# A change to a kernel

A Trainium2 kernel in raw Bass. Each change is traced through the code before it is run; then its result is given, and at the end why.

## The inputs

From the reference program:

~~~python
D_MODEL = 1024
BATCH = 1
SEQ = 512
DEPTH = 2
MEM_LEN = 256
EPS = 1e-6
N_EVEN = (DEPTH + 1) // 2
N_ODD = DEPTH // 2
HEAD_DIM = 64
SWA_Q_HEADS = (D_MODEL // 2) // HEAD_DIM
SWA_KV_HEADS = SWA_Q_HEADS // 4
WINDOW = 128
SWA_Q_COLS = SWA_Q_HEADS * HEAD_DIM
SWA_KV_COLS = SWA_KV_HEADS * HEAD_DIM
SWA_COLS = SWA_Q_COLS + 2 * SWA_KV_COLS
RWKV_HEADS = (D_MODEL // 2) // HEAD_DIM
RWKV_WIDTH = RWKV_HEADS * HEAD_DIM
RWKV_DECAY_RANK = 64
RWKV_A_RANK = 64
RWKV_GATE_RANK = 128
RWKV_COLS = 3 * RWKV_WIDTH + RWKV_DECAY_RANK + RWKV_A_RANK + RWKV_GATE_RANK
RWKV_LN_EPS = 64e-5
EVEN_IN_COLS = SWA_COLS + RWKV_COLS
EVEN_MIX_WIDTH = SWA_Q_COLS + RWKV_WIDTH
GLA_HEADS = 4
GLA_KEY_WIDTH = D_MODEL // 2
GLA_VAL_WIDTH = D_MODEL
GLA_DK = GLA_KEY_WIDTH // GLA_HEADS
GLA_DV = GLA_VAL_WIDTH // GLA_HEADS
GLA_GATE_RANK = 16
GLA_GATE_NORM = 16.0
GLA_CHUNK = 64
ODD_IN_COLS = 2 * GLA_KEY_WIDTH + 2 * GLA_VAL_WIDTH + GLA_GATE_RANK
XA_HEADS = 4
XA_HEAD_DIM = 128
~~~

The reference program's inputs, by name, type and shape:

~~~text
x: float32 [1, 512, 1024]
mem: float32 [1, 256, 1024]
norm_mix: float32 [2, 1024]
norm_xattn: float32 [2, 1024]
norm_moe: float32 [2, 1024]
norm_final: float32 [1024]
ev_w_in: float32 [1, 1024, 2560]
ev_sinks: float32 [1, 8]
ev_mu: float32 [1, 1792]
ev_w0: float32 [1, 512]
ev_w2: float32 [1, 64, 512]
ev_a0: float32 [1, 512]
ev_a2: float32 [1, 64, 512]
ev_g2: float32 [1, 128, 512]
ev_k_k: float32 [1, 512]
ev_k_a: float32 [1, 512]
ev_r_k: float32 [1, 8, 64]
ev_lnx_w: float32 [1, 512]
ev_lnx_b: float32 [1, 512]
ev_w_out: float32 [1, 1024, 1024]
od_w_in: float32 [1, 1024, 3088]
od_gate_up: float32 [1, 16, 512]
od_gate_b: float32 [1, 512]
od_onorm: float32 [1, 256]
od_w_out: float32 [1, 1024, 1024]
mem_norm: float32 [1024]
mem_wk: float32 [1024, 512]
mem_wv: float32 [1024, 512]
xa_wq: float32 [2, 1024, 512]
xa_wo: float32 [2, 512, 1024]
moe_w_group: float32 [2, 1024, 4]
moe_b_group: float32 [2, 4]
moe_w_expert: float32 [2, 1024, 32]
moe_b_expert: float32 [2, 32]
moe_w1: float32 [2, 32, 1024, 512]
moe_w3: float32 [2, 32, 1024, 512]
moe_w2: float32 [2, 32, 512, 1024]
~~~

## The kernel

This version passes the check below. Parts that the changes do not touch are left out, as marked.

~~~python
from contextlib import ExitStack
import concourse.bass as bass
from concourse import mybir
from concourse.alu_op_type import AluOpType as ALU
F32 = mybir.dt.float32
I32 = mybir.dt.int32
U32 = mybir.dt.uint32
ACT = mybir.ActivationFunctionType
AX = mybir.AxisListType
P = 128
SEQ, D, MEM = 512, 1024, 256
KD = D // P
TT = SEQ // P
MT = MEM // P
HD = 64
CH = 128
# ... lines 17 to 40 left out
LOADS = [("ev_kvx", 0), ("ev_q", 2), ("ev_k", 1), ("ev_r", 2), ("ev_v", 0), ("ev_o0", 1), ("ev_o1", 0),
# ... lines 42 to 46 left out
DONE = {"ev_kvx": ("proj_done", 8), "ev_q": ("proj_done", 6), "ev_k": ("proj_done", 12), "ev_r": ("post_v", 2),
        "ev_v": ("proj_done", 20), "ev_o0": ("res_done", 4), "ev_o1": ("res_done", 8),
        "xk": ("proj_done", 24), "xv": ("proj_done", 30), "xq0": ("proj_done", 28), "xo0": ("res_done", 16),
        "od_q": ("proj_done", 34), "od_k": ("proj_done", 38), "od_v0": ("proj_done", 42), "od_v1": ("proj_done", 46),
        "od_gd": ("proj_done", 47), "od_og0": ("proj_done", 55), "od_og1": ("proj_done", 59),
        "od_o0": ("res_done", 24), "od_o1": ("res_done", 24), "xq1": ("proj_done", 63), "xo1": ("res_done", 32)}
# ... lines 53 to 59 stand in the diff
GATE_AT = (16, 17, 19, 20)
LORA_BANK = (2, 3, 4, 5, 6, 7, 2, 3)
SCORES = [(1, 0), (1, 1), (0, 0), (0, 1)]
TURN_BANK = (0, 2, 3, 0)
def use_of(name):
    slot, loaded, former = dict(LOADS)[name], 0, None
    for n, sl in LOADS:
        if sl == slot:
# ... lines 68 to 71 left out
class Steps:
    def __init__(self, eng, sem):
        self.eng, self.sem, self.n, self.base = eng, sem, 0, 0
    def did(self, ins):
        ins.then_inc(self.sem, 1)
        self.n += 1
    def settle(self):
        self.eng.wait_ge(self.sem, self.base + self.n)
# ... lines 80 to 91 left out
def trunk(nc, a, hrows, out):
    with ExitStack() as ctx:
        KB = 1024
        cursor = [16512]
        def sb(name, shape, dt=F32, at=None):
            size = 4
            for n in shape[1:]:
                size *= n
            if at is None:
                at = cursor[0]
                cursor[0] += -(-size // 32) * 32
            return nc.alloc_sbuf_tensor_at(name, shape, dt, offset=at, align_bytes=4)
        XT = sb("XT", [P, KD, SEQ])
        HT_AT = cursor[0]
        HT = sb("HT", [P, KD, SEQ])
        RING = cursor[0]
        W = [sb(f"W{i}", [P, 4096]) for i in range(6)]
        W8 = [w[:, :].rearrange("p (k n) -> p k n", k=8) for w in W]
        W4 = [w[:, :].rearrange("p (k n) -> p k n", k=4) for w in W]
        WORK = cursor[0]
        cursor[0] += 72 * KB
        ident = sb("ident", [P, P])
        ones = sb("ones", [P, P])
        pair = sb("pair", [P, P])
        tri = sb("tri", [P, 2, P])
# ... lines 117 to 121 left out
        cst = sb("cst", [P, 2])
        small = sb("small", [P, 10, 8])
        assert cursor[0] <= nc.sbuf_usable_end, cursor[0]
        rs = sb("rs", [P, SEQ], at=WORK + 62 * KB)
        def col(name, k):
            c = PARAMS[name][0] + k
            return par[:, c:c + 1]
# ... lines 129 to 148 left out
        AR = sb("AR", [P, 4, 2, CH], at=S3)
        BT = sb("BT", [P, 4, CH], at=S3 + 4 * KB)
        KT = sb("KT", [P, 4, CH], at=S3 + 6 * KB)
# ... lines 152 to 167 left out
        VC = sb("VC", [P, 4, CH], at=WORK + 68 * KB)
# ... lines 169 to 188 left out
        gq = sb("gq", [P, 4, SEQ], at=WORK)
        gk = sb("gk", [P, 4, SEQ], at=WORK + 8 * KB)
        gv = sb("gv", [P, TT, D], at=WORK + 16 * KB)
        gl = sb("gl", [P, 4, SEQ], at=WORK + 32 * KB)
        og = sb("og", [P, KD, SEQ], at=WORK + 40 * KB)
        gup = sb("gup", [16, SEQ], at=WORK + 56 * KB)
        gdT = sb("gdT", [16, SEQ], at=WORK + 58 * KB)
# ... lines 196 to 204 left out
        gat = sb("gat", [P, 4, CH], at=S3 + 46 * KB)
# ... lines 206 to 208 left out
        mkT = sb("mkT", [P, 4, MEM], at=WORK + 64 * KB)
        mv = sb("mv", [P, MT, 512], at=WORK + 68 * KB)
        xsq = sb("xsq", [P, KD, SEQ], at=WORK + 24 * KB)
# ... lines 212 to 221 stand in the diff
        desc = sb("desc", [P, NG], at=WORK + 2 * KB + 64)
        idc = sb("idc", [P, 1], I32, at=WORK + 2 * KB + 96)
        wr = sb("wr", [P, KD, NR], at=WORK + 4 * KB)
        hk = sb("hk", [P, TT, D], at=WORK + 8 * KB)
        sqm = sb("sqm", [P, 4, SEQ], at=WORK + 24 * KB)
        LT = sb("LT", [P, SEQ], at=WORK + 62 * KB)
        mroot = small[:, 9, 0:4]
        mrs = small[:, 9, 4:8]
# ... lines 230 to 241 left out
        gate, eid = tab("gate", [P, TT, 2]), tab("eid", [P, TT, 2])
# ... lines 243 to 255 left out
        xg = sb("xg", [P, D], at=M3)
        xgT = sb("xgT", [P, KD, P], at=M3 + 4 * KB)
        ysb = sb("ysb", [P, D], at=M3 + 8 * KB)
        hs = [sb(f"hs{b}", [P, FF], at=M3 + 12 * KB + 2 * KB * b) for b in range(2)]
# ... lines 260 to 271 stand in the diff
            "iv_tl", "iv_tr", "iv_u", "iv_ul", "iv_v", "iv_x", "akv_done", "akv_in", "wt_done", "wt_in", "u_done", "u_in",
            "og_in", "g_cs", "g_exp", "g_scaled", "g_turned", "g_tok", "g_mat", "g_masked", "g_y", "g_sq", "g_sum", "g_ln", "g_rs",
# ... lines 274 to 278 left out
            "xg_in", "spread_in", "added", "add_in", "gb_step", "go",
# ... lines 280 to 285 left out
        def _(sp):
# ... lines 287 to 303 left out
            for h, name in enumerate(("ev_o0", "ev_o1")):
                w = a["ev_w_out"][0][:, 512 * h:512 * h + 512]
                dst = W8[dict(LOADS)[name]]
# ... lines 307 to 309 left out
            def load(name):
                slot, _, former = use_of(name)
                if former:
                    sp.wait_ge(s[former[0]], former[1])
                for dst, src in sources[name]:
                    if len(dst.shape) == 3 and len(src.shape) == 2:
                        src = src.rearrange("(k p) n -> p k n", p=P)
# ... lines 317 to 373 left out
            dst = out[0].rearrange("(t p) d -> t p d", p=P)
# ... lines 375 to 379 left out
        def _(pool):
# ... lines 381 to 467 left out
            def add_squares(i, squares, width=SEQ):
                acc = squares[:, 0, :]
                for k in range(1, SQUARES_ADDED[i]):
                    pool.wait_ge(s["sq_ready"], KD * (i - 1) + k + 1)
                    ins = g.tensor_tensor(acc, acc, squares[:, k, :], ALU.add)
                    if k + 1 < SQUARES_ADDED[i]:
                        st.then(ins)
                ins.then_inc(s["sq_added"], 1)
# ... lines 476 to 516 left out
            even()
            add_squares(1, memN, MEM)
# ... lines 519 to 530 stand in the diff
            sc = nc.scalar
            n = {"proj": 0, "norm": 1, "xt": 8}
            act.sem_inc(s["ck_y_in"], 1)
            act.sem_inc(s["y_in"], 1)
            act.dma_start(prow[0:16, :], a["norm_mix"].rearrange("a b -> (a b)").rearrange("(r p) -> r p", p=P)).then_inc(s["gain_in"], 16)
            for t in range(TT):
                act.wait_ge(x_in[t], 16)
                st.did(sc.activation(HT[:, 2 * t:2 * t + 2, :], xin[:, t, :].rearrange("p (k n) -> p k n", k=2), ACT.Square,
# ... lines 539 to 541 left out
            sc.activation(xrs, xss, ACT.Sqrt, bias=cst[:, 0:1], scale=1.0 / D).then_inc(s["row_root"], 1)
            for name, (c0, k) in PARAMS.items():
                if name == "norm_mix":
                    continue
                src = a[name]
                while len(src.shape) > 1:
                    src = src.rearrange({2: "a b -> (a b)", 3: "a b c -> (a b c)"}[len(src.shape)])
                act.dma_start(prow[c0:c0 + k, :], src.rearrange("(r p) -> r p", p=P)).then_inc(s["par_in"], 16)
# ... lines 550 to 553 left out
                act.dma_start(brow[0:1, o + NG:o + NR], a["moe_b_expert"][L:L + 1, :]).then_inc(s["brow_in"], 16)
# ... lines 555 to 570 stand in the diff
                    st.then(ins)
                else:
                    ins.then_inc(sem, 1)
                    act.wait_ge(sem, value)
                return sc.activation(dst, dst, ACT.Exp, scale=-0.5)
            def take(dst, src=None, last=True, func=ACT.Copy, **k):
                act.wait_ge(s["proj_done"], n["proj"] + 1)
                if src is None:
                    src = ps[:, n["proj"] % 2, :]
                ins = sc.activation(dst, src, func, **k)
                if last:
                    ins.then_inc(s["proj_taken"], 1)
                    n["proj"] += 1
            def even():
                act.wait_ge(s["consts"], 1)
                def swa_exp(b):
# ... lines 587 to 589 left out
                    sc.activation(ses, ses, ACT.Exp).then_inc(s["sm_exp"], 1)
                def swa_pt(b):
                    act.wait_ge(s["sm_turned"], b + 1)
                    sc.activation(spT[:, :].rearrange("p (b n) -> p b n", b=4), ps[:, 4:8, :], ACT.Copy).then_inc(s["sm_pt"], 1)
                def swa_out(b):
                    act.wait_ge(s["sm_pv"], b + 1)
                    sc.activation(SO[:, :, b * P:b * P + P], ps[:, 2, :].rearrange("p (j q) -> p j q", j=4), ACT.Copy).then_inc(s["sm_out"], 1)
                tiles = [X2[:, 0, :], X2[:, 1, :]] + [t[:, j, :] for t in (Kt, Rt, Vt) for j in range(4)]
# ... lines 598 to 603 left out
                def lora_tile(i):
                    j, r = i // 2, i % 2
                    act.wait_ge(s["lora_done"], i + 1)
                    sc.activation((SGt, At)[r][:, j, :], ps[:, LORA_BANK[i], :], ACT.Sigmoid,
                                  bias=col("ev_w0", 4 * r + j)).then_inc(s["lora_taken"], 1)
# ... lines 609 to 674 left out
                for c in range(NCH):
                    for k in range(4):
                        turned(c, k)
                    for i, (q, r) in enumerate(SCORES):
                        act.wait_ge(s["ck_kmat"], 4 * c + i + 1)
                        sc.activation(MK[:, 2 * q:2 * q + 2, r, :, :].rearrange("p j x t -> p j (x t)"),
                                      ps[:, 4 + 2 * q + r, :].rearrange("p (j n) -> p j n", j=2), ACT.Copy).then_inc(s["ck_kraw"], 1)
                    for l in range(1, LEVELS):
                        for r in range(2):
                            act.wait_ge(s["iv_u"], c * (2 * LEVELS - 2) + (2 * l + r - 1))
                            sc.activation(UL[r][:, :, :].rearrange("p j t -> p (j t)"), ps[:, r, :], ACT.Copy).then_inc(s["iv_ul"], 1)
                        if l == 2:
                            act.wait_ge(s["akv_done"], c + 1)
                            sc.activation(AKV[:, :], ps[:, 3, :], ACT.Copy).then_inc(s["akv_in"], 1)
# ... lines 689 to 691 left out
                    sc.activation(WT[:, :, :].rearrange("p j t -> p (j t)"), ps[:, 2, :], ACT.Copy).then_inc(s["wt_in"], 1)
                    act.wait_ge(s["u_done"], c + 1)
                    sc.activation(Us[:, :, :, :].rearrange("p j r v -> p (j r v)"), ps[:, 0, :], ACT.Copy).then_inc(s["u_in"], 1)
                    act.wait_ge(s["ck_y"], c + 1)
                    sc.activation(HT[:, 4:8, c * CH:c * CH + CH], ps[:, 3, :].rearrange("p (j t) -> p j t", j=4),
                                  ACT.Copy).then_inc(s["ck_y_in"], 1)
                act.wait_ge(s["post_v"], 1)
                sc.activation(KKt[:, :, :], HT[:, 4:8, :], ACT.Square).then_inc(s["post_a"], 1)
                act.wait_ge(s["post_p"], 2)
                inverse_root(At[:, :, :], ps[:, 4:8, :], HD, 1).then_inc(s["post_a"], 1)
# ... lines 702 to 704 left out
                for q in range(4):
                    st.then(sc.activation(memT[:, 2 * q:2 * q + 2, :], ps[:, MEM_BANK[q], :].rearrange("p (k t) -> p k t", k=2), ACT.Copy))
# ... lines 707 to 718 stand in the diff
                    for t in range(TT):
                        q = 4 * (h % 2) + t
                        ins = sc.activation(xp[:, h % 2, t, :], ps[:, 4 + 2 * (h % 2) + t // 2, MEM * (t % 2):MEM * (t % 2) + MEM], ACT.Exp,
                                            bias=snm[:, q:q + 1], scale=P ** -0.5, accum_out=sden[:, q:q + 1])
                    ins.then_inc(s["sm_exp"], 1)
# ... lines 724 to 740 stand in the diff
                    take(mv[:, 1, :])
                take_turned(3)
                for h in range(4):
                    act.wait_ge(s["sm_pv"], 4 + 4 * L + h + 1)
# ... lines 745 to 759 stand in the diff
                st.then(sc.activation(ge[:, :, :], gl[:, :, :], ACT.Abs))
                st.then(sc.activation(ge[:, :, :], ge[:, :, :], ACT.Exp, scale=-1.0))
                sc.activation(ge[:, :, :], ge[:, :, :], ACT.Ln, bias=1.0).then_inc(s["pre_a"], 1)
                def take_keys(c):
# ... lines 764 to 777 stand in the diff
                    sc.activation(gsq[:, :, :], y, ACT.Square).then_inc(s["g_sq"], 1)
                    sc.activation(HT[:, :, c * CH:c * CH + CH], y, ACT.Copy).then_inc(s["g_sq"], 1)
# ... lines 780 to 784 left out
                    inverse_root(grs[:, :, :].rearrange("p h t -> p (h t)"), ps[:, 0, :], 256, 0, s["g_ln"], c + 1).then_inc(s["g_rs"], 1)
                n["xt"] += 8
            def moe(L, pairs):
                for k in range(KD):
                    act.wait_ge(s["xt_ready"], n["xt"] - 7 + k)
                    sc.activation(HT[:, k, :], XT[:, k, :], ACT.Copy, scale=col("norm_moe", 8 * L + k)).then_inc(s["mx_in"], 1)
                    if k >= 4:
                        act.wait_ge(s["mx_added"], (KD - 2) * L + k - 3)
                    sc.activation(sqm[:, 0 if k == 0 else 1 + (k - 1) % 3, :], XT[:, k, :], ACT.Square).then_inc(s["mx_sq"], 1)
                act.wait_ge(s["logit_done"], L + 1)
                sc.activation(LT[0:NR, :], ps[0:NR, 4, :], ACT.Copy).then_inc(s["lt_in"], 1)
                act.wait_ge(s["mx_sum"], L + 1)
                sc.activation(mroot, ps[:, 7, 0:TT], ACT.Sqrt, bias=cst[:, 0:1], scale=1.0 / D).then_inc(s["mx_root"], 1)
                act.wait_ge(s["mx_rs"], L + 1)
                for t in range(TT):
                    act.wait_ge(s["h_turned"], TT * L + t + 1)
                    sc.activation(hk[:, t, :].rearrange("p (k q) -> p k q", k=KD),
                                  ps[:, 2 * (t % 2):2 * (t % 2) + 2, :].rearrange("p b (q k) -> p k (b q)", k=KD), ACT.Copy,
                                  scale=mrs[:, t:t + 1]).then_inc(s["h_taken"], 1)
# ... lines 804 to 818 left out
                def gate_hidden(b, i):
                    act.wait_ge(s["hs_turned"], i * 2 + (pairs * 2 + (b + 1)))
                    sc.activation(sl[b][:, :, :], ps[:, 4, :].rearrange("p (f c) -> p f c", f=4)[:, :, 0:BLK], ACT.Silu).then_inc(s["sl_in"], 1)
# ... lines 822 to 838 left out
                n["xt"] += 8
# ... lines 840 to 842 left out
            pairs = moe(0, 0)
# ... lines 844 to 853 stand in the diff
            n = {"proj": 0, "norm": 0, "xt": 8, "added": 0}
            def mm(o, l, r, first=True, last=True):
                return te.matmul(o, l, r, start=first, stop=last)
            for name, first in (("hh_done", 1), ("hh_half", 1), ("y_done", 1), ("xg_turned", 1), ("added", 8)):
                pe.sem_inc(s[name], first)
            pe.wait_ge(s["ident_in"], 1)
            pe.wait_ge(s["gain_in"], 16)
            te.transpose(ps[:, 0, 0:16], prow[0:16, :], ident[0:16, 0:16]).then_inc(s["par_turned"], 1)
            for t in range(TT):
                pe.wait_ge(x_in[t], 16)
                for k in X_ORDER:
                    if t == 0 and k == 0:
                        pe.wait_ge(s["par_ready"], 1)
# ... lines 867 to 894 stand in the diff
            def bank():
                return ps[:, n["proj"] % 2, :]
            def weights(name):
                slot, loaded, _ = use_of(name)
                pe.wait_ge(w_loaded[slot], loaded)
                return slot
            def residual(tiles_of, count, ready=None, between=None, at=2, cols=slice(0, SEQ)):
                for mt in range(KD):
                    if mt >= 2:
                        pe.wait_ge(s["xt_ready"], n["xt"] + mt - 1)
                    pairs = tiles_of(mt)
                    for k, (l, r) in enumerate(pairs):
                        if ready and mt == 0:
                            ready(k)
                        ins = mm(ps[:, at + mt % 2, cols], l, r, k == 0, k == len(pairs) - 1)
                    ins.then_inc(s["res_done"], 1)
                    if between:
                        between(mt)
                n["xt"] += 8
            def even():
                pe.wait_ge(s["xt_ready"], 1)
                pe.wait_ge(s["row_diag"], 1)
                mm(ps[:, 7, :], ones[:, :], rs[:, :]).then_inc(s["sum_ready"], 1)
                n["norm"] += 1
                pe.wait_ge(s["consts"], 1)
                slot = weights("ev_kvx")
# ... lines 921 to 941 left out
                slot = weights("ev_q")
# ... lines 943 to 952 left out
                slot = dict(LOADS)["ev_kvx"]
# ... lines 954 to 1018 left out
                for name in ("ev_k", "ev_r", "ev_v"):
                    slot = weights(name)
# ... lines 1021 to 1049 left out
                def turn_chunk(c, k):
                    src = (AR[:, :, 0, :], BT[:, :, :], KT[:, :, :], VC[:, :, :])[k]
# ... lines 1052 to 1154 left out
                def memory(mt):
                    if mt == 0:
                        pe.wait_ge(s["mem_in"], 16)
                        for q in range(4):
                            for k in (2 * q, 2 * q + 1):
                                for t in range(MT):
                                    o = 256 * (k % 2) + t * P
# ... lines 1162 to 1168 stand in the diff
                head_sums(lambda j: HT[:, 4 + j, :])
                half_tile(1)
# ... lines 1171 to 1179 left out
            def logits(L, i):
                if i == 0:
                    pe.wait_ge(s["wr_in"], 32 * (L + 1))
                for k in (2 * i, 2 * i + 1):
                    pe.wait_ge(s["mx_in"], KD * L + k + 1)
                    r = 64 * (k % 2)
                    ins = mm(ps[r:r + NR, 4, :], wr[:, k, :], HT[:, k, :], k < 2, k >= KD - 2)
# ... lines 1187 to 1203 stand in the diff
                    pe.wait_ge(s["proj_taken"], base + h + 1)
                    if h >= 2:
                        pe.wait_ge(s["sm_exp"], off + h - 1)
                    for t in range(TT):
                        ins = mm(ps[:, 4 + 2 * (h % 2) + t // 2, MEM * (t % 2):MEM * (t % 2) + MEM], xq[:, h, t * P:t * P + P], mkT[:, h, :])
# ... lines 1209 to 1217 left out
                def pv(h):
                    if h < 2:
                        pe.wait_ge(s["proj_taken"], n["proj"] - 1 + h)
                    else:
                        pe.wait_ge(s["sm_out"], off + h - 1)
                    pe.wait_ge(s["sm_pt"], off + h + 1)
                    for t in range(MT):
# ... lines 1225 to 1230 stand in the diff
                turn(0)
                scores(1)
# ... lines 1233 to 1236 left out
                if L == 0:
# ... lines 1238 to 1242 left out
                    pe.wait_ge(s["proj_taken"], n["proj"])
# ... lines 1244 to 1255 left out
                    if mt in LOGITS_AT:
                        logits(L, LOGITS_AT.index(mt))
# ... lines 1258 to 1269 stand in the diff
                        project(bank(), [(HT[:, k, t * P:t * P + P], W8[slot][:, k, :]) for k in range(KD)])
                slot = weights("od_gd")
                project(ps[0:16, n["proj"] % 2, :], [(W8[slot][:, k, 0:16], HT[:, k, :]) for k in range(KD)])
                pe.wait_ge(s["gup_in"], 16)
                pe.wait_ge(s["proj_taken"], n["proj"])
                for j in range(4):
                    project(bank(), [(gup[:, P * j:P * j + P], gdT[:, :])])
                def open_chunk(c):
# ... lines 1278 to 1284 left out
                    ins.then_inc(s["g_mat"], 1)
                for name in ("od_og0", "od_og1"):
                    slot = weights(name)
# ... lines 1288 to 1292 left out
                pe.wait_ge(s["proj_taken"], n["proj"])
# ... lines 1294 to 1316 left out
                def tiles(cols):
                    return lambda mt: [(W8[slots[mt // 4]][:, k, P * (mt % 4):P * (mt % 4) + P], HT[:, k, cols]) for k in range(KD)]
                pe.wait_ge(s["g_out"], NCH // 2)
                pe.wait_ge(s["g_sq"], 2 * NCH)
                for mt in range(KD):
                    if mt >= 2:
                        pe.wait_ge(s["half_in"], KD + mt - 1)
                    for k, (l, r) in enumerate(tiles(slice(0, SEQ // 2))(mt)):
                        ins = mm(ps[:, 2 + mt % 2, 0:SEQ // 2], l, r, k == 0, k == KD - 1)
# ... lines 1326 to 1332 stand in the diff
                        ins = te.matmul(ps[:, 7, t:t + 1], sqm[:, slot, t * P:t * P + P], ones[:, 0:1], start=first and t == 0, stop=False,
                                        skip_group_check=True)
# ... lines 1335 to 1353 left out
                ins = te.matmul(ps[:, 4, 0:P], tri[:, 0, :], msk[:, :, :].rearrange("p t e -> p (t e)"), start=True, stop=False,
                                skip_group_check=True)
# ... lines 1356 to 1444 left out
                def taken(k):
                    if k >= 4:
                        pe.wait_ge(s["xt_ready"], n["xt"] + k - 3)
                pe.wait_ge(s["xgT_in"], trips + (pairs + (L + 1)))
                add_pair(taken)
                n["xt"] += 8
                return trips
            even()
            cross(0)
            pairs = moe(0, 0)
# ... lines 1455 to 1467 stand in the diff
        def _(dve):
            st = Steps(dve, s["v_step"])
            ve = nc.vector
            n = {"norm": 0, "xt": 8}
            def bcast(ap, shape):
                return ap.broadcast_to(shape)
# ... lines 1474 to 1476 left out
            for i, k in enumerate(X_ORDER):
# ... lines 1478 to 1484 left out
                ve.tensor_copy(XT[:, k, :], ps[:, k, :]).then_inc(s["xt_ready"], 1)
            def norm(src, dst, width, gain, first):
                n["norm"] += 1
                dve.wait_ge(s["rstd_ready"], n["norm"] - 1)
                for k in range(KD):
                    ve.scalar_tensor_tensor(dst[:, k, :], src[:, k, :], col(gain, first + k), rs[:, 0:width], ALU.mult, ALU.mult).then_inc(s["h_ready"], 1)
            def residual(between=None, at=2, cols=slice(0, SEQ)):
                for mt in range(KD):
                    if between:
                        between(mt)
                    dve.wait_ge(s["res_done"], n["res"] + mt + 1)
# ... lines 1496 to 1501 stand in the diff
                dve.wait_ge(s["sum_ready"], 1)
                n["norm"] += 1
                for k in range(KD):
                    ve.scalar_tensor_tensor(HT[:, k, :], XT[:, k, :], col("norm_mix", k), ps[:, 7, :], ALU.mult, ALU.mult).then_inc(s["h_ready"], 1)
# ... lines 1506 to 1519 left out
                def end_softmax(b):
# ... lines 1521 to 1523 left out
                    ve.tensor_tensor(sp[:, :, :], sp[:, :, :], bcast(srec.unsqueeze(2), [P, 8, 2 * P]), ALU.mult).then_inc(s["sm_norm"], 1)
                tiles = [X2[:, 0, :], X2[:, 1, :]] + [t[:, j, :] for t in (Kt, Rt, Vt) for j in range(4)]
                def shift(i):
                    dst = tiles[i]
# ... lines 1528 to 1540 left out
                first = slice(0, CH)
# ... lines 1542 to 1661 left out
                def add_half(mt):
                    dve.wait_ge(s["half_done"], mt + 1)
                    ve.tensor_tensor(XT[:, mt, :], ps[:, 2 + mt % 2, :], XT[:, mt, :], ALU.add).then_inc(s["half_in"], 1)
                add_half(0)
                dve.wait_ge(s["post_p"], 1)
                ve.scalar_tensor_tensor(HT[:, 4:8, :], ps[:, 4:8, :], -1.0 / HD, HT[:, 4:8, :], ALU.mult, ALU.add).then_inc(s["post_v"], 1)
# ... lines 1668 to 1676 left out
                st.then(ve.tensor_tensor(HT[:, 4:8, :], SGt[:, :, :], At[:, :, :], ALU.mult))
                ve.tensor_tensor(HT[:, 4:8, :], HT[:, 4:8, :], Vt[:, :, :], ALU.add).then_inc(s["post_v"], 1)
# ... lines 1679 to 1681 left out
                def memory(mt):
                    if mt == 4:
# ... lines 1684 to 1691 stand in the diff
                    st.then(ve.tensor_reduce(smx[:, q], ps[:, p:p + 2, :].rearrange("p b (t k) -> p (b t) k", t=2), AX.X, ALU.max))
                    ve.tensor_scalar(snm[:, q], smx[:, q], -(P ** -0.5), None, ALU.mult).then_inc(s["sm_max"], 1)
                def weigh(h):
                    q = slice(4 * (h % 2), 4 * (h % 2) + 4)
# ... lines 1696 to 1724 stand in the diff
                st.then(ve.tensor_copy(gmid[:, :, :], gep[:, :, :].rearrange("p h (c t) -> p h c t", t=CH)[:, :, :, CH - 1]))
# ... lines 1726 to 1740 stand in the diff
                        mask(c)
                    if c + 1 < NCH:
                        dve.wait_ge(s["g_added"], c + 1)
                        st.then(ve.tensor_tensor(gsn[:, :, :], ps[:, 4:6, :].rearrange("p b (h v) -> p (b h) v", h=2), gsn[:, :, :], ALU.add))
                        ve.tensor_tensor(gsn[:, :, :], gsn[:, :, :], bcast(gnext[:, :, c:c + 1], [P, 4, 256]), ALU.mult).then_inc(s["g_state"], 1)
                for mt in range(KD):
# ... lines 1747 to 1754 stand in the diff
                dve.wait_ge(s["mx_root"], L + 1)
# ... lines 1756 to 1766 left out
                ve.tensor_tensor(gex[:, :, :], groups, bcast(gm[:, :].unsqueeze(2), [P, TT, NG]), ALU.subtract).then_inc(s["plan_v"], 1)
# ... lines 1768 to 1855 left out
                def pair_of_blocks(i, first=False):
                    gated(0, i)
                    if not first:
                        for k in range(KD):
                            dve.wait_ge(s["added"], i * 8 + (pairs * 8 + (k + 1)))
                            ve.tensor_tensor(XT[:, k, :], ps[:, SUM_BANKS[k % 4], :], XT[:, k, :], ALU.add).then_inc(s["add_in"], 1)
# ... lines 1862 to 1866 left out
                pair_of_blocks(0, first=True)
                with dve.Fori(1, trips) as i:
                    pair_of_blocks(i)
                dve.wait_ge(s["add_in"], (trips + pairs) * 8 + 2)
# ... lines 1871 to 1876 stand in the diff
            cross(0)
            pairs = moe(0, 0)
# ... lines 1879 to 1885 stand in the diff
        "moe_w_group", "moe_b_group", "moe_w_expert", "moe_b_expert", "moe_w1", "moe_w3", "moe_w2"]
# ... lines 1887 to 1902 left out
~~~

## The check

Each version is built for the chip and then run in the instruction-level simulator with its race detector on. The run must end, and the outputs must be finite and agree with the reference within bounds. A version can fail by a data race, a semaphore race, a deadlock, NaN or inf, wrong values, a read of memory that it has not written, or a refusal by the build. The simulator fills memory that was never written with NaN and refuses most reads of bytes that still belong to an earlier tile. The race detector takes semaphore waits and drains, with what follows from them, as order. Queue order serves between TensorE's matmuls and transposes, except in the row-tile case below; on another engine it does not order a compute instruction's write after an earlier compute instruction's read, whatever the distance. It also counts as data races, when nothing orders them, two engines on one PSUM bank and 32-partition quadrant, reads included; two matmuls from different row tiles of one tiling mode into one bank and quadrant; and two Pool instructions in which different Q7 cores both read or both write the same 16 partitions, the cores being counted from each operand's start partition. A wait on an engine's compute instruction covers its earlier compute instructions. Most reads of SBUF or PSUM bytes last written under another tensor's name are refused, padding included.

## Change 1, to the kernel above

~~~diff
--- before.py
+++ after.py
@@ -53,7 +53,7 @@
 PLAN_V, PLAN_P = 5, 4
 SCORES_AT, TURN_AT, PV_AT, SUM_AT = (1, 6, 12, 18), (5, 11, 17, 22), (6, 12, 18, 23), (8, 11)
 MEM_BANK = (0, 1, 4, 5)
-SQUARES_ADDED = (1, KD, KD - 1, 4, KD - 1, 4)
+SQUARES_ADDED = (1, KD, KD, KD, KD, KD)
 LOGITS_AT = (3, 5, 7)
 X_ORDER = (7, 1, 2, 3, 4, 5, 6, 0)
 BONUS_BANK = (7, 6, 5, 7)
@@ -212,10 +212,13 @@
         memin = sb("memin", [P, MT, D], at=WORK)
         memT = sb("memT", [P, KD, MEM], at=WORK + 8 * KB)
         memN = sb("memN", [P, KD, MEM], at=WORK + 16 * KB)
+        XC = sb("XC", [P, KD, SEQ], at=WORK + 40 * KB)
+        sqo = sb("sqo", [P, KD, SEQ], at=WORK + 8 * KB)
+        ncol = small[:, 9, 0:4]
         xq = sb("xq", [P, 4, SEQ], at=WORK + 24 * KB)
         xo = sb("xo", [P, 4, SEQ], at=WORK + 32 * KB)
-        xp = sb("xp", [P, 2, 4, MEM], at=WORK + 40 * KB)
-        xpT = [sb(f"xpT{h}", [P, 2, SEQ], at=WORK + (48, 52, 56, 0)[h] * KB) for h in range(4)]
+        xp = sb("xp", [P, 2, 4, MEM], at=HT_AT)
+        xpT = [sb(f"xpT{h}", [P, 2, SEQ], at=(HT_AT + 8 * KB, HT_AT + 12 * KB, WORK + 56 * KB, WORK)[h]) for h in range(4)]
         io = sb("io", [P, SEQ], at=WORK)
         io64 = sb("io64", [P, 8], at=WORK + 2 * KB)
         tokid = sb("tokid", [P, TT], at=WORK + 2 * KB + 32)
@@ -260,12 +263,12 @@
         sl = [sb(f"sl{b}", [P, 4, BLK], at=M3 + 16 * KB + KB * b) for b in range(2)]
         act_ = [sb(f"act{b}", [P, 4, BLK], at=M3 + 18 * KB + KB * b) for b in range(2)]
         spread = sb("spread", [P, SEQ], at=M3 + 20 * KB)
-        osb = sb("osb", [P, TT, D], at=WORK)
+        osb = sb("osb", [P, TT, D], at=WORK + 24 * KB)
         ps = ctx.enter_context(nc.psum_tensor("ps", [P, 8, 512], F32))
         s = {n: ctx.enter_context(nc.semaphore(n)) for n in (
             "v_step", "a_step", "g_step",
             "ident_in", "consts", "gain_in", "par_in", "brow_in", "par_turned", "par_ready", "row_root", "row_diag", "x_turned", "lora_in",
-            "xt_ready", "sq_ready", "sq_added", "sum_ready", "rstd_ready", "h_ready", "proj_done", "proj_taken", "res_done",
+            "xt_ready", "sq_ready", "scaled_a", "scaled_v", "og_silu", "sq_added", "sum_ready", "rstd_ready", "h_ready", "proj_done", "proj_taken", "res_done",
             "sm_scored", "sm_max", "sm_exp", "sm_norm", "sm_turned", "sm_pt", "sm_pv", "sm_out",
             "shifted", "lora_done", "lora_taken", "kk_max", "pre_a", "pre_p", "post_v", "post_a", "post_p", "gate_done", "gate_in", "bonus_sum", "bonus_p", "bonus_in", "half_done", "half_in",
             "ck_scan", "ck_mid", "ck_cs", "ck_rh", "ck_sn", "ck_exp", "ck_el", "ck_vc", "ck_turned", "ck_tok", "ck_mat", "ck_masked", "ck_kmat", "ck_kraw", "ck_kmask", "ck_sd", "ck_y", "ck_y_in", "ck_s",
@@ -519,12 +522,12 @@
             add_squares(2, xsq)
             prepare(0)
             pairs = moe(0, 0)
-            add_squares(3, HT)
+            add_squares(3, sqo)
             odd()
             add_squares(4, xsq)
             prepare(1)
             moe(1, pairs)
-            add_squares(5, HT)
+            add_squares(5, sqo)
         @block.scalar
         def _(act):
             st = Steps(act, s["a_step"])
@@ -555,16 +558,30 @@
             act.dma_start(lora[0:64, 0, :], a["ev_w2"][0]).then_inc(s["lora_in"], 16)
             act.dma_start(lora[64:128, 0, :], a["ev_a2"][0]).then_inc(s["lora_in"], 16)
             act.dma_start(lora[:, 1, :], a["ev_g2"][0]).then_inc(s["lora_in"], 16)
-            def norm(src, squares, width, early=False):
+            def norm(src, squares, width):
                 for k in range(KD):
-                    if early:
-                        act.wait_ge(s["xt_ready"], n["xt"] - 7 + k)
                     sc.activation(squares[:, k, :], src[:, k, :], ACT.Square).then_inc(s["sq_ready"], 1)
                 n["norm"] += 1
+                factor(width)
+            def scaled(dst, squares, weight, first, step=1):
+                for k in range(KD):
+                    act.wait_ge(s["xt_ready"], n["xt"] - 7 + k)
+                    if k % step == 0:
+                        sc.activation(dst[:, k, :], XT[:, k, :], ACT.Copy, scale=col(weight, first + k)).then_inc(s["scaled_a"], 1)
+                    sc.activation(squares[:, k, :], XT[:, k, :], ACT.Square).then_inc(s["sq_ready"], 1)
+                n["norm"] += 1
+            def factor(width=SEQ, columns=None):
                 act.wait_ge(s["sum_ready"], n["norm"])
-                if n["norm"] > 1:
-                    act.wait_ge(s["h_ready"], 8 * (n["norm"] - 1))
-                inverse_root(rs[:, 0:width], ps[:, 7, 0:width], D, 0).then_inc(s["rstd_ready"], 1)
+                if columns is not None:
+                    st.did(sc.activation(ncol, columns, ACT.Ln, bias=cst[:, 0:1], scale=1.0 / D))
+                if width:
+                    st.did(sc.activation(rs[:, 0:width], ps[:, 7, 0:width], ACT.Ln, bias=cst[:, 0:1], scale=1.0 / D))
+                st.settle()
+                if width:
+                    ins = sc.activation(rs[:, 0:width], rs[:, 0:width], ACT.Exp, scale=-0.5)
+                if columns is not None:
+                    ins = sc.activation(ncol, ncol, ACT.Exp, scale=-0.5)
+                ins.then_inc(s["rstd_ready"], 1)
             def inverse_root(dst, src, count, eps, sem=None, value=None):
                 ins = sc.activation(dst, src, ACT.Ln, bias=cst[:, eps:eps + 1], scale=1.0 / count)
                 if sem is None:
@@ -707,12 +724,16 @@
                 norm(memT, memN, MEM)
                 n["xt"] += 8
             def cross(L):
-                norm(XT, xsq, SEQ, early=True)
+                scaled(XC, xsq, "norm_xattn", 8 * L)
                 for o, k, w in ((0, NG, a["moe_w_group"]), (NG, NX, a["moe_w_expert"])):
                     act.dma_start(wr[:, :, o:o + k], w[L].rearrange("(k p) n -> p k n", p=P)).then_inc(s["wr_in"], 16)
                 if L == 0:
-                    for j in range(4):
+                    take(mkT[:, 0, :], ps[:, n["proj"] % 2, 0:MEM])
+                factor()
+                if L == 0:
+                    for j in range(1, 4):
                         take(mkT[:, j, :], ps[:, n["proj"] % 2, 0:MEM])
+                n["proj"] += 4
                 off = 4 * (L + 1)
                 def exps(h):
                     act.wait_ge(s["sm_max"], off + h + 1)
@@ -724,17 +745,14 @@
                 def take_turned(h):
                     act.wait_ge(s["sm_turned"], off + h + 1)
                     sc.activation(xpT[h][:, :, :], ps[:, 2:4, :], ACT.Copy).then_inc(s["sm_pt"], 1)
-                take(xq[:, 0, :])
-                take(xq[:, 1, :])
                 exps(0)
-                take(xq[:, 2, :])
                 take_turned(0)
                 exps(1)
                 exps(2)
-                take(xq[:, 3, :])
                 take_turned(1)
                 exps(3)
                 if L == 0:
+                    act.wait_ge(s["proj_taken"], n["proj"])
                     take(mv[:, 0, :])
                 take_turned(2)
                 if L == 0:
@@ -745,15 +763,17 @@
                     sc.activation(xo[:, h, :], ps[:, (n["proj"] + h) % 2, :], ACT.Copy).then_inc(s["sm_out"], 1)
                 n["xt"] += 8
             def odd():
-                norm(XT, HT, SEQ, early=True)
+                scaled(HT, sqo, "norm_mix", 8, step=2)
                 act.dma_start(gup[:, :], a["od_gate_up"][0]).then_inc(s["gup_in"], 16)
-                for t in (gq, gk):
-                    for j in range(4):
-                        take(t[:, j, :])
+                factor(columns=ps[:, 6, 0:TT])
+                n["proj"] += 8
+                act.wait_ge(s["rstd_ready"], n["norm"] - 1)
+                act.wait_ge(s["proj_taken"], n["proj"])
                 for h in range(2):
                     for t in range(TT):
-                        take(gv[:, t, 512 * h:512 * h + 512])
-                take(gdT[:, :], ps[0:16, n["proj"] % 2, :])
+                        take(gv[:, t, 512 * h:512 * h + 512], scale=ncol[:, t:t + 1])
+                n["proj"] += 1
+                act.wait_ge(s["proj_taken"], n["proj"])
                 for j in range(4):
                     take(gl[:, j, :], func=ACT.Identity, bias=col("od_gate_b", j))
                 act.wait_ge(s["proj_taken"], n["proj"])
@@ -764,14 +784,16 @@
                     act.wait_ge(s["g_turned"], c + 1)
                     sc.activation(gkt[:, :], ps[:, 7, :], ACT.Copy).then_inc(s["g_tok"], 1)
                 for j in range(KD):
-                    take(og[:, j, :], func=ACT.Silu)
+                    act.wait_ge(s["proj_taken"], n["proj"] + j + 1)
+                    sc.activation(og[:, j, :], og[:, j, :], ACT.Silu).then_inc(s["og_silu"], 1)
                     if j == KD - 2:
                         take_keys(0)
-                    if j == 2:
+                    if j == 1:
                         act.wait_ge(s["g_cs"], 1)
                         sc.activation(gep[:, :, :], gcs[:, :, :], ACT.Exp, scale=1.0 / GATE_NORM)
                         sc.activation(gem[:, :, :], gcs[:, :, :], ACT.Exp, scale=-1.0 / GATE_NORM)
                         sc.activation(gfirst[:, :, :], gmid[:, :, :], ACT.Exp, scale=1.0 / GATE_NORM).then_inc(s["g_exp"], 1)
+                n["proj"] += KD
                 for c in range(NCH):
                     act.wait_ge(s["g_y"], c + 1)
                     y = ps[:, 2:4, :].rearrange("p b (k t) -> p (b k) t", k=4)
@@ -844,10 +866,13 @@
             odd()
             cross(1)
             moe(1, pairs)
-            norm(XT, HT, SEQ, early=True)
+            scaled(HT, sqo, "norm_final", 0, step=2)
+            factor(width=0, columns=ps[:, 7, 0:TT])
+            act.wait_ge(s["rstd_ready"], n["norm"] - 1)
             for t in range(TT):
                 act.wait_ge(s["f_turned"], t + 1)
-                sc.activation(osb[:, t, :].rearrange("p (b n) -> p b n", b=2), ps[:, 2 * (t % 2):2 * (t % 2) + 2, :], ACT.Copy).then_inc(s["f_taken"], 1)
+                sc.activation(osb[:, t, :].rearrange("p (b n) -> p b n", b=2), ps[:, 2 * (t % 2):2 * (t % 2) + 2, :], ACT.Copy,
+                              scale=ncol[:, t:t + 1]).then_inc(s["f_taken"], 1)
         @block.tensor
         def _(pe):
             te = nc.tensor
@@ -867,28 +892,32 @@
                     ins = te.transpose(ps[:, k, t * P:t * P + P], xin[:, t, k * P:k * P + P], ident[:, :])
                     if t + 1 == TT:
                         ins.then_inc(s["x_turned"], 1)
-            def norm(dst, width):
-                pe.wait_ge(s["xt_ready"], n["xt"])
-                if n["norm"] > 1:
-                    pe.wait_ge(s["rstd_ready"], n["norm"] - 1)
-                first = SQUARES_ADDED[n["norm"]]
-                if first > 1:
-                    n["added"] += 1
-                    pe.wait_ge(s["sq_added"], n["added"])
-                for k in [0] + list(range(first, KD)):
-                    if k or first == 1:
-                        pe.wait_ge(s["sq_ready"], KD * (n["norm"] - 1) + k + 1)
-                    ins = mm(ps[:, 7, 0:width], ones[:, :], dst[:, k, :], k == 0, k == KD - 1 or first == KD)
+            def sums(squares, width=SEQ, columns=None):
+                pe.wait_ge(s["rstd_ready"], n["norm"] - 1)
+                pe.wait_ge(s["sq_added"], n["norm"])
+                if width:
+                    ins = mm(ps[:, 7, 0:width], ones[:, :], squares[:, 0, :])
+                if columns is not None:
+                    for t in range(TT):
+                        ins = te.matmul(columns[:, t:t + 1], squares[:, 0, t * P:t * P + P], ones[:, 0:1], start=t == 0, stop=False,
+                                        skip_group_check=True)
                 ins.then_inc(s["sum_ready"], 1)
                 n["norm"] += 1
             def normed(k):
-                pe.wait_ge(s["h_ready"], 8 * (n["norm"] - 1) + k + 1)
-            def project(o, pairs, first=False):
+                pe.wait_ge(s["h_ready"], k + 1)
+            def scaled(i, k):
+                if i % 2 == 0:
+                    pe.wait_ge(s["scaled_a"], 12 * (i // 2) + k + 1)
+                elif k % 2 == 0:
+                    pe.wait_ge(s["scaled_a"], 12 * (i // 2) + 8 + k // 2 + 1)
+                else:
+                    pe.wait_ge(s["scaled_v"], 4 * (i // 2) + k // 2 + 1)
+            def project(o, pairs, ready=None):
                 if n["proj"] >= 2:
                     pe.wait_ge(s["proj_taken"], n["proj"] - 1)
                 for k, (l, r) in enumerate(pairs):
-                    if first:
-                        normed(k)
+                    if ready is not None:
+                        scaled(ready, k)
                     ins = mm(o, l, r, k == 0, k == len(pairs) - 1)
                 n["proj"] += 1
                 ins.then_inc(s["proj_done"], 1)
@@ -1162,7 +1191,8 @@
                                     ins = te.transpose(ps[:, MEM_BANK[q], o:o + P], memin[:, t, k * P:k * P + P], ident[:, :])
                             ins.then_inc(s["mem_turned"], 1)
                     if mt == 2:
-                        norm(memN, MEM)
+                        pe.wait_ge(s["xt_ready"], n["xt"])
+                        sums(memN, MEM)
                 half_tile(0)
                 pe.wait_ge(s["ck_y_in"], NCH + 1)
                 pe.wait_ge(s["bonus_in"], 4)
@@ -1187,17 +1217,19 @@
                 if i == 3:
                     ins.then_inc(s["logit_done"], 1)
             def cross(L):
-                norm(xsq, SEQ)
                 if L == 0:
                     pe.wait_ge(s["h_ready"], 16)
                     slot = weights("xk")
                     for j in range(4):
                         project(ps[:, n["proj"] % 2, 0:MEM], [(W8[slot][:, k, P * j:P * j + P], memN[:, k, :]) for k in range(KD)])
+                        if j == 0:
+                            sums(xsq)
                 slot = weights(f"xq{L}")
                 off = 4 * (L + 1)
                 base = n["proj"]
                 def queries(h):
-                    project(bank(), [(W8[slot][:, k, P * h:P * h + P], HT[:, k, :]) for k in range(KD)], first=h == 0)
+                    project(bank(), [(W8[slot][:, k, P * h:P * h + P], XC[:, k, :]) for k in range(KD)],
+                            ready=2 * L if h == 0 else None)
                 def memory_values(t):
                     project(bank(), [(memN[:, k, t * P:t * P + P], W8[dict(LOADS)["xv"]][:, k, :]) for k in range(KD)])
                 def scores(h):
@@ -1225,6 +1257,8 @@
                         ins = mm(ps[:, (n["proj"] + h) % 2, :], mv[:, t, P * h:P * h + P], xpT[h][:, t, :], t == 0, t == MT - 1)
                     ins.then_inc(s["sm_pv"], 1)
                 queries(0)
+                if L:
+                    sums(xsq)
                 queries(1)
                 scores(0)
                 queries(2)
@@ -1258,12 +1292,14 @@
                 residual(lambda mt: [(W4[wo][:, k, P * mt:P * mt + P], xo[:, k, :]) for k in range(4)], 4,
                          ready=lambda k: pe.wait_ge(s["sm_out"], off + k + 1), between=between)
             def odd():
-                norm(HT, SEQ)
+                pe.wait_ge(s["xt_ready"], n["xt"] - 3)
                 for name in ("od_q", "od_k"):
                     slot = weights(name)
                     for j in range(4):
                         project(bank(), [(W8[slot][:, k, P * j:P * j + P], HT[:, k, :]) for k in range(KD)],
-                                first=name == "od_q" and j == 0)
+                                ready=1 if name == "od_q" and j == 0 else None)
+                        if name == "od_q" and j == 0:
+                            sums(sqo, columns=ps[:, 6, 0:TT])
                 for name in ("od_v0", "od_v1"):
                     slot = weights(name)
                     for t in range(TT):
@@ -1326,7 +1362,7 @@
                     ins.then_inc(s["half_done"], 1)
                 pe.wait_ge(s["g_out"], NCH)
                 pe.wait_ge(s["g_tok"], NCH - 1)
-                residual(tiles(slice(SEQ // 2, SEQ)), KD, at=0, cols=slice(SEQ // 2, SEQ))
+                residual(tiles(slice(SEQ // 2, SEQ)), KD, at=4, cols=slice(SEQ // 2, SEQ))
             def moe(L, pairs):
                 def token_sums(slot, first):
                     for t in range(TT):
@@ -1455,13 +1491,15 @@
             odd()
             cross(1)
             moe(1, pairs)
-            norm(HT, SEQ)
+            pe.wait_ge(s["xt_ready"], n["xt"] - 2)
             for t in range(TT):
+                if t == 2:
+                    sums(sqo, width=0, columns=ps[:, 7, 0:TT])
                 if t >= 2:
                     pe.wait_ge(s["f_taken"], t - 1)
                 for k in range(KD):
                     if t == 0:
-                        normed(k)
+                        scaled(3, k)
                     ins = te.transpose(ps[:, 2 * (t % 2) + k // 4, P * (k % 4):P * (k % 4) + P], HT[:, k, t * P:t * P + P], ident[:, :])
                 ins.then_inc(s["f_turned"], 1)
         @block.vector
@@ -1496,6 +1534,10 @@
                     ve.tensor_tensor(XT[:, mt, cols], ps[:, at + mt % 2, cols], XT[:, mt, cols], ALU.add).then_inc(s["xt_ready"], 1)
                 n["res"] += 8
             n["res"] = 0
+            def take(dst, i, parts=P):
+                dve.wait_ge(s["proj_done"], i + 1)
+                dve.wait_ge(s["proj_taken"], i)
+                ve.tensor_tensor(dst, ps[0:parts, i % 2, :], rs[0:parts, :], ALU.mult).then_inc(s["proj_taken"], 1)
             def even():
                 dve.wait_ge(s["xt_ready"], KD)
                 dve.wait_ge(s["par_ready"], 1)
@@ -1684,8 +1726,11 @@
                         norm(memT, memN, MEM, "mem_norm", 0)
                 residual(memory)
             def cross(L):
-                norm(XT, HT, SEQ, "norm_xattn", 8 * L)
+                first = (24, 59)[L]
                 off = 4 * (L + 1)
+                dve.wait_ge(s["rstd_ready"], 2 + 2 * L)
+                def query(h):
+                    take(xq[:, h, :], first + h)
                 def find_max(h):
                     q, p = slice(4 * (h % 2), 4 * (h % 2) + 4), 4 + 2 * (h % 2)
                     dve.wait_ge(s["sm_scored"], off + h + 1)
@@ -1696,29 +1741,50 @@
                     dve.wait_ge(s["sm_exp"], off + h + 1)
                     st.then(ve.reciprocal(srec[:, q], sden[:, q]))
                     ve.tensor_tensor(xp[:, h % 2, :, :], xp[:, h % 2, :, :], bcast(srec[:, q].unsqueeze(2), [P, 4, MEM]), ALU.mult).then_inc(s["sm_norm"], 1)
+                query(0)
+                query(1)
                 find_max(0)
                 weigh(0)
+                query(2)
                 find_max(1)
                 find_max(2)
                 weigh(1)
+                query(3)
                 weigh(2)
                 find_max(3)
                 weigh(3)
                 residual()
             def odd():
-                norm(XT, HT, SEQ, "norm_mix", 8)
+                dve.wait_ge(s["rstd_ready"], 3)
+                for j in range(4):
+                    take(gq[:, j, :], 30 + j)
+                for j in range(4):
+                    take(gk[:, j, :], 34 + j)
+                take(gdT[:, :], 46, 16)
+                def gate(j):
+                    take(og[:, j, :], 51 + j)
+                def weigh(j):
+                    dve.wait_ge(s["og_silu"], j + 1)
+                    ve.tensor_scalar(og[:, j, :], og[:, j, :], col("od_onorm", j % 2), None, ALU.mult).then_inc(s["og_in"], 1)
+                def mask(c):
+                    dve.wait_ge(s["g_mat"], c + 1)
+                    ve.tensor_tensor(gat[:, :, :], ps[:, 6, :].rearrange("p (h t) -> p h t", h=4),
+                                     bcast(tri[:, 1, :].unsqueeze(1), [P, 4, CH]), ALU.mult).then_inc(s["g_masked"], 1)
                 dve.wait_ge(s["proj_taken"], 51)
                 st.then(ve.tensor_scalar(gz[:, :, :], gl[:, :, :], 0.0, None, ALU.min))
+                gate(0)
                 dve.wait_ge(s["pre_a"], 8)
                 st.then(ve.tensor_tensor(gl[:, :, :], gz[:, :, :], ge[:, :, :], ALU.subtract))
                 for c in range(NCH):
                     for j in range(4):
                         ins = ve.tensor_tensor_scan(gcs[:, j, c * CH:c * CH + CH], ones[:, :], gl[:, j, c * CH:c * CH + CH], 0.0, ALU.mult, ALU.add)
                 st.then(ins)
+                gate(1)
                 cs = gcs[:, :, :].rearrange("p h (c t) -> p (h c) t", t=CH)
                 mids = gmid[:, :, :].rearrange("p h c -> p (h c)").unsqueeze(2)
                 st.then(ve.tensor_copy(mids, cs[:, :, CH // 2 - 1:CH // 2]))
                 ve.tensor_tensor(cs, cs, bcast(mids, [P, 4 * NCH, CH]), ALU.subtract).then_inc(s["g_cs"], 1)
+                gate(2)
                 dve.wait_ge(s["g_exp"], 1)
                 ve.memset(gnext[:, :, :], 1.0)
                 ve.scalar_tensor_tensor(gq[:, :, :], gq[:, :, :], P ** -0.5, gep[:, :, :], ALU.mult, ALU.mult)
@@ -1726,15 +1792,15 @@
                 st.then(ve.tensor_tensor(gnext[:, :, 0:NCH - 1], gmid[:, :, 0:NCH - 1], gfirst[:, :, 1:NCH], ALU.mult))
                 ve.tensor_tensor(gk[:, :, :], gk[:, :, :], gem[:, :, :], ALU.mult).then_inc(s["g_scaled"], 1)
                 ve.memset(gsn[:, :, :], 0.0).then_inc(s["g_state"], 1)
-                def mask(c):
-                    dve.wait_ge(s["g_mat"], c + 1)
-                    ve.tensor_tensor(gat[:, :, :], ps[:, 6, :].rearrange("p (h t) -> p h t", h=4),
-                                     bcast(tri[:, 1, :].unsqueeze(1), [P, 4, CH]), ALU.mult).then_inc(s["g_masked"], 1)
-                for j in range(KD):
-                    if j == KD - 1:
-                        mask(0)
-                    dve.wait_ge(s["proj_taken"], 52 + j)
-                    ve.tensor_scalar(og[:, j, :], og[:, j, :], col("od_onorm", j % 2), None, ALU.mult).then_inc(s["og_in"], 1)
+                weigh(0)
+                weigh(1)
+                for j in range(3, KD - 1):
+                    gate(j)
+                    weigh(j - 1)
+                mask(0)
+                gate(KD - 1)
+                weigh(KD - 2)
+                weigh(KD - 1)
                 dve.wait_ge(s["g_state"], 1)
                 for c in range(NCH):
                     if c:
@@ -1747,8 +1813,9 @@
                     dve.wait_ge(s["half_done"], KD + mt + 1)
                     cols = slice(0, SEQ // 2)
                     ve.tensor_tensor(XT[:, mt, cols], ps[:, 2 + mt % 2, cols], XT[:, mt, cols], ALU.add).then_inc(s["half_in"], 1)
-                residual(at=0, cols=slice(SEQ // 2, SEQ))
+                residual(at=4, cols=slice(SEQ // 2, SEQ))
             def moe(L, pairs):
+                weight, first = (("norm_mix", 8), ("norm_final", 0))[L]
                 o = 8 + NR * L
                 dve.wait_ge(s["logit_done"], L + 1)
                 ve.tensor_copy(LT[64:64 + NR, :], ps[64:64 + NR, 4, :]).then_inc(s["lt_in"], 1)
@@ -1871,6 +1938,9 @@
                 for k in range(KD):
                     dve.wait_ge(s["added"], (trips + pairs) * 8 + (k + 1))
                     ve.tensor_tensor(XT[:, k, :], ps[:, SUM_BANKS[k % 4], :], XT[:, k, :], ALU.add).then_inc(s["xt_ready"], 1)
+                    if k % 2:
+                        dve.wait_ge(s["xt_ready"], 24 * (L + 1) + k + 1)
+                        ve.tensor_scalar(HT[:, k, :], XT[:, k, :], col(weight, first + k), None, ALU.mult).then_inc(s["scaled_v"], 1)
                 dve.sem_inc(s["add_in"], 8)
                 return trips
             even()
@@ -1879,7 +1949,6 @@
             odd()
             cross(1)
             moe(1, pairs)
-            norm(XT, HT, SEQ, "norm_final", 0)
 _INS = ["x", "mem", "norm_mix", "norm_xattn", "norm_moe", "norm_final", "ev_w_in", "ev_sinks", "ev_mu", "ev_w0", "ev_w2",
         "ev_a0", "ev_a2", "ev_g2", "ev_k_k", "ev_k_a", "ev_r_k", "ev_lnx_w", "ev_lnx_b", "ev_w_out", "od_w_in",
         "od_gate_up", "od_gate_b", "od_onorm", "od_w_out", "mem_norm", "mem_wk", "mem_wv", "xa_wq", "xa_wo",
~~~

### Trace

1. Hunks in order.
- SQUARES_ADDED: Pool now sums all eight squares for norms 1 to 5.
- Buffers: XC at WORK+40K..56K, sqo at WORK+8K..24K, ncol in small row 9, xp and xpT0/1 moved into HT's bytes, osb moved to WORK+24K..40K.
- Semaphores scaled_a, scaled_v, og_silu. Pool sums sqo instead of HT.
- ACT: `scaled` and `factor` replace the early norm; query, gq, gk, gdT and og evacuations leave ACT; gv and osb take `scale=ncol`.
- PE: `sums`, `scaled`, `project(ready=)`; column sums into bank 6 (odd) or 7 (final); odd residual moves from banks 0/1 to 4/5; waits on xt_ready become partial.
- DVE: `take` multiplies PSUM by rs; gates interleave with the scan; odd k of HT is scaled inside moe; three norms go.

2. Norm counters. ACT starts at 1, so memory gives 2, cross(0) 3, odd 4, cross(1) 5, final 6; `sum_ready` is awaited at these values and rstd_ready becomes 1..5. PE starts sums at n=1: sq_added 1, 2, 3, 4, 5 with rstd_ready 0..4. Pool adds i=1..5, one sq_added each. DVE waits 2 in cross(0), 3 in odd, 4 in cross(1) (`2 + 2 * L`). ACT waits `n["norm"] - 1` = 3 and 5. All agree.

3. scaled_a and scaled_v. cross gives 8 and odd 4, so 12 per layer. PE i=1, k=6: 8+3+1=12. i=2, k=0: 13. i=3, k=0: 12+8+1=21. scaled_v for i=3, k=7: 4+3+1=8. DVE's own wait `24 * (L + 1) + k + 1`: xt_ready is 8+8+8=24 before moe(0) and 48 before moe(1). It settles the XT write before the multiply.

4. proj_taken now has two writers; can a wait be met by the wrong increment? Indices: mk 20..23 on ACT, xq 24..27 on DVE, mv 28..29 on ACT, gq/gk 30..37 on DVE, gv 38..45 on ACT, gd 46 on DVE, gl 47..50 on ACT, og 51..58 on DVE, xq1 59..62 on DVE. At each handover the new writer waits: DVE by `dve.wait_ge(s["proj_taken"], i)`, ACT by its waits at 28, 38 and 47. ACT's skips bring n from 24 to 28, 30 to 38, 46 to 47, 51 to 59 and 59 to 63. Increments are therefore chained and no wait is ambiguous.

5. rs loses its h_ready guard. cross(0): PE's sums come after `pe.wait_ge(s["h_ready"], 16)`, so sum_ready 3 orders ACT's write after DVE's memN reads. odd: ACT has awaited proj_taken 28, past the last query. cross(1): the og loop awaits proj_taken 59, past the last gate. rs shares WORK+62K with LT; LT is written after logits, which follow the queries, and rs is rewritten in full by odd and cross(1) before it is read. The offsets of some odd buffers are left out; a clash at 62K cannot be judged.

6. `factor`: Ln into ncol and rs use `st.did`, then `st.settle()`, then Exp. With both present the increment rides on the second Exp, and a wait on it covers the first. With width=0 only ncol runs. ncol's bytes equal mroot's, in the same tensor; gv reads it after rstd_ready 3, and DVE's mroot use precedes xt_ready from moe.

7. Buffer overlaps.
- xq (24K..32K) over xsq: DVE writes after rstd_ready, which follows PE's sum and Pool's last sq_added.
- gk and gv over sqo: gk follows rstd_ready 3 on DVE, gv on ACT through its explicit wait.
- sqo over hk: xt_ready from moe descends from the gathered rows.
- xp over HT: the first Exp waits sm_max, whose scores stand behind the residual's HT matmuls on PE. moe's HT writes wait for cross-residual xt_ready, behind every pv.
- XC over og in cross(1): xt_ready follows g_out. XC in cross(0) over even's buffers at 40K..56K: their offsets are left out, though ACT writes only after even's residual has begun to land.
- osb over sqm: f_turned is after moe's end; sqo at 8K..24K is not touched by osb.

8. DVE writing HT odd k in moe's last loop: who still reads HT? The old ACT squares wrote the same HT[:, k] on the same xt_ready counts, and DVE has the increment's own history. The logits and transposes that read HT precede the adds.

9. PSUM. Odd residual at 4/5: DVE's last read of `ps[:, 4:6, :]` is at c=2, before the instruction that increments g_state, on which chunk 3's use of gsn depends; the PE wait itself is left out. Next, cross(1) queries use banks 1 and 0 while DVE may still read 4/5: disjoint. `scores(0)` writes 4/5 after proj_taken 60, a DVE instruction behind its residual. Bank 7 sums precede `scores(1)`, which needs query(1), hence rstd_ready. Bank 6 columns are read before rstd_ready 3, long before g_mat. Final: t=0 writes banks 0 and 1 after xt_ready 54, i.e. adds k=0..5 done; t=1 writes 2 and 3 after all `scaled(3, k)`, which imply k=7. Whether adds 6 and 7 use banks 0 or 1 rests on SUM_BANKS, left out. The waits n-3 and n-2 are those that free the slots of k=4 and k=5, consistent with slots 0 and 1 being banks 0 and 1.

10. Column sums. `start=t == 0` clears the bank's bits and later columns overwrite, which the Trainium skill's PSUM page states for a clear bit. Each column has sqo's 128 tokens as stationary and a ones column as moving: per-token sums on partitions, the layout ncol needs. The same form is in `token_sums`.

11. Deadlock in cross(0)? PE: mk j=0, sums, then j=2 waits proj_taken 21, which ACT gives before `factor()`. ACT factor needs sum_ready 3, already issued. queries(0) waits 23, taken after factor. DVE query(0) waits 24. query(2) stands after weigh(0); PE issues queries(2) before turn(0). query(3) follows weigh(1); turn(2) needs the xpT copy of turn(1), and the old ACT order took query 3 before that copy, so PE's queries(3) stands no later than that. It closes.

12. Deadlock in odd? Project 30, then sums, so factor can run before project 32 waits 31. Gates: gate(0) takes 51, gate(1) 52, then g_cs. ACT silu j=1 waits proj_taken 53 = gate(1), then g_cs, then g_exp. gate(2) precedes DVE's g_exp wait and needs project 53, whose wait is 52. weigh(0), weigh(1) need og_silu 2, given before g_exp. Loop j=3: gate(3), weigh(2) needs og_silu 3, from gate(2). Before mask(0), gates to 6 are done; project 58 waits 57, so PE reaches it without gate(7). Closed, with open_chunk(0)'s exact place left out.

13. Final order: PE does sums at t=2 before its f_taken wait; ACT's factor and ncol precede its f_turned loop. No cycle. Pool's sum needs only sq_ready.

14. Values. The gain is applied to XT before the matmul and the row factor after it: q, k, gate and gd times rs along tokens in the free axis, gv and the output times ncol along token partitions. gl comes from the normalised gdT. Silu acts after scaling. Algebra matches. DVE `take` has one PSUM input and one SBUF input, legal; `parts=16` starts at partition 0.

15. Weighing: no printed line fails. The riskiest new access is proj_taken shared by ACT and DVE with PE banks 0/1, closed by `dve.wait_ge(s["proj_taken"], i)` and ACT's handover waits. Residual doubt lies in left-out offsets (rs's longer life, XC over even's data) and SUM_BANKS. Forecast: it passes.

Verdict before the run: it passes the check (chance of passing: 73 in 100).

### Result

The version passed the check. It also gave the right result on a Trainium2 chip.

## Why change 1 passed

A near version failed with a data race:

~~~text
PsumBankConflict: PSUM bank conflict (core 0): DVE READ(ps) and the earlier PE WRITE(ps) both use PSUM bank 1, partitions 0-31, and nothing orders them: the earlier instruction is PE instruction #3165 and engine DVE is only synchronized with PE instructions through #3158.
Prior Instruction I-5050 :  PE Matmult wait:S[scaled_a]>=19 out=[dt.float32@ps_set+512:[[4096, 128], [1, 512]]] in=[dt.float32@XC_147_set+3072:[[4096, 128], [1, 512]], dt.float32@W0_51_set+3072:[[4096, 128], [1, 128]]] start_tensor_calc=False stop_tensor_calc=False tile_size=(128, 128) tile_position=(0, 0) 
[cut]
~~~

From that version to this one:

~~~diff
--- before.py
+++ after.py
@@ -1363,5 +1363,5 @@
                 pe.wait_ge(s["g_out"], NCH)
                 pe.wait_ge(s["g_tok"], NCH - 1)
-                residual(tiles(slice(SEQ // 2, SEQ)), KD, at=0, cols=slice(SEQ // 2, SEQ))
+                residual(tiles(slice(SEQ // 2, SEQ)), KD, at=4, cols=slice(SEQ // 2, SEQ))
             def moe(L, pairs):
                 def token_sums(slot, first):
@@ -1814,5 +1814,5 @@
                     cols = slice(0, SEQ // 2)
                     ve.tensor_tensor(XT[:, mt, cols], ps[:, 2 + mt % 2, cols], XT[:, mt, cols], ALU.add).then_inc(s["half_in"], 1)
-                residual(at=0, cols=slice(SEQ // 2, SEQ))
+                residual(at=4, cols=slice(SEQ // 2, SEQ))
             def moe(L, pairs):
                 weight, first = (("norm_mix", 8), ("norm_final", 0))[L]
~~~

The place most likely to break is cross(1)'s start. The removed PE `norm` opened with `pe.wait_ge(s["xt_ready"], n["xt"])`, so DVE had read the odd residual's banks 0 and 1 fully before the first query wrote. Now `queries(0)` waits for the residual only per k, through `scaled`. Project 59 writes bank 59 % 2 = 1.

With `at=0`, mt=7 sits in bank 0 + 7 % 2 = 1. The message's matmul has offset 512 (bank 1), reads XC at 3072 = 6 × 512, and waits scaled_a 19 = 12 + 6 + 1. That covers tile 6 of XT, but not DVE's read of tile 7, likely the unnamed read. The two differing lines are the PE and DVE `residual(` calls.

`residual(..., at=4, ...)` moves both sides to banks 4 and 5. PE next writes those in `scores(0)`, after `pe.wait_ge(s["proj_taken"], base + h + 1)`, 59 + 0 + 1 = 60. DVE's query(0) makes that increment after its residual, and by the check's text a wait on an engine's compute instruction covers its earlier compute instructions. Banks 4 and 5 are free beforehand: the half loop's `pe.wait_ge(s["half_in"], KD + mt - 1)` waits for DVE adds that follow the last `ps[:, 4:6, :]` read.

The rule, two engines on one bank and quadrant need an order, comes from the check and the message; the Trainium skill's PSUM page agrees.

The trace in hindsight. The forecast was right. Step 9 decided it: "cross(1) queries use banks 1 and 0 while DVE may still read 4/5: disjoint", with the proj_taken 60 wait before `scores(0)`. Step 15 still ranked the shared proj_taken as the riskiest access; the near version broke at the banks.

Step 9's "the PE wait itself is left out" holds for the wait on g_state, but the step missed that another closing wait is printed, `pe.wait_ge(s["half_in"], KD + mt - 1)`, first value 8 + 2 - 1 = 9, which DVE reaches after its chunk loop.

Steps 5, 7, 8, 9, 11 and 12 rested partly on left-out lines: offsets, HT's readers in moe, SUM_BANKS, PE's turn and chunk order. The pass settles for the simulator that none of these fails there; the chip run gave the right result too.

To carry over. When a full wait before a matmul group is replaced by per-tile waits, check which PSUM bank the group writes first and whether another engine still has a tile of the preceding phase to read from that bank.
